# A change to a kernel

A Trainium2 kernel in Tile. Each change is traced through the code before it is run; then its result is given, and at the end why.

## The inputs

From the reference program:

~~~python
D_MODEL = 2048
BATCH = 1
SEQ = 256
DEPTH = 2
N_MEM = 256
N_MIXERS = 2
N_DIFF_LAYERS = (DEPTH + 1) // 2
N_MLA_LAYERS = DEPTH // 2
ROPE_THETA = 500000.0
Q_BLOCK = 128
EPS = 1e-6
DA_HEAD_DIM = 128
DA_HEADS = D_MODEL // (2 * DA_HEAD_DIM)
DA_ROT = DA_HEAD_DIM // 4
MLA_NOPE = 128
MLA_ROPE = 64
MLA_V = 128
MLA_HEADS = D_MODEL // MLA_V
MLA_Q_LORA = D_MODEL // 4
MLA_KV_LORA = D_MODEL // 4
CA_HEADS = 4
CA_HEAD_DIM = 128
D_FF = 4 * D_MODEL
kernel_name = "hybrid_diffattn_mla_memxattn_sqrelu"
_drawn_inputs = setup_inputs
def setup_inputs(seed: int = 0) -> dict:
    key = jax.random.key(seed)
    ks = jax.random.split(key, 22)
    D = D_MODEL
    return {
        "x": _normal(ks[0], (BATCH, SEQ, D), 1.0),
        "mem": _normal(ks[1], (BATCH, N_MEM, D), 1.0),
        "positions": jnp.broadcast_to(jnp.arange(SEQ, dtype=jnp.int32), (BATCH, SEQ)),
        "attn_norm": _gain(ks[2], (DEPTH, D)),
        "cross_norm": _gain(ks[3], (DEPTH, D)),
        "mlp_norm": _gain(ks[4], (DEPTH, D)),
        "mem_norm": _gain(ks[5], (D,)),
        "final_norm": _gain(ks[6], (D,)),
        "da_wqkv": _normal(ks[7], (N_DIFF_LAYERS, D, 3 * D), D ** -0.5),
        "da_lambda": _normal(ks[8], (N_DIFF_LAYERS, 4, DA_HEAD_DIM), 0.1),
        "da_subln": _gain(ks[9], (N_DIFF_LAYERS, 2 * DA_HEAD_DIM)),
        "da_wo": _normal(ks[10], (N_DIFF_LAYERS, D, D), D ** -0.5),
        "mla_wdown": _normal(ks[11], (N_MLA_LAYERS, D, MLA_Q_LORA + MLA_KV_LORA + MLA_ROPE), D ** -0.5),
        "mla_q_norm": _gain(ks[12], (N_MLA_LAYERS, MLA_Q_LORA)),
        "mla_kv_norm": _gain(ks[13], (N_MLA_LAYERS, MLA_KV_LORA)),
        "mla_wuq": _normal(ks[14], (N_MLA_LAYERS, MLA_Q_LORA, MLA_HEADS * (MLA_NOPE + MLA_ROPE)), MLA_Q_LORA ** -0.5),
        "mla_wukv": _normal(ks[15], (N_MLA_LAYERS, MLA_KV_LORA, MLA_HEADS * (MLA_NOPE + MLA_V)), MLA_KV_LORA ** -0.5),
        "mla_wo": _normal(ks[16], (N_MLA_LAYERS, MLA_HEADS * MLA_V, D), (MLA_HEADS * MLA_V) ** -0.5),
        "ca_wq": _normal(ks[17], (DEPTH, D, CA_HEADS * CA_HEAD_DIM), D ** -0.5),
        "ca_wkv": _normal(ks[18], (DEPTH, D, 2 * CA_HEADS * CA_HEAD_DIM), D ** -0.5),
        "ca_wo": _normal(ks[19], (DEPTH, CA_HEADS * CA_HEAD_DIM, D), (CA_HEADS * CA_HEAD_DIM) ** -0.5),
        "mlp_wup": _normal(ks[20], (DEPTH, D, D_FF), D ** -0.5),
        "mlp_wdown": _normal(ks[21], (DEPTH, D_FF, D), D_FF ** -0.5),
    }
def setup_inputs(seed=0):
    import zlib
    import numpy as np
    out = dict(_drawn_inputs(seed))
    spreads = {}
    factors = {'cross_norm': 8.0,
     'mlp_norm': 2.703,
     'mem_norm': 8.0,
     'final_norm': 2.789,
     'da_subln': 3.83,
     'mla_q_norm': 8.0,
     'mla_kv_norm': 8.0}
    for name, (base, spread) in spreads.items():
        noise = np.random.default_rng([zlib.crc32(name.encode()), seed]).standard_normal(out[name].shape)
        drawn = base * np.exp(spread * noise) if base else spread * noise
        out[name] = __import__('jax').numpy.asarray(drawn.astype(out[name].dtype))
    for name, factor in factors.items():
        out[name] = (out[name] * factor).astype(out[name].dtype)
    return out
~~~

## The kernel

This version passes the check below. Parts that the changes do not touch are left out, as marked.

~~~python
import math
from contextlib import ExitStack, nullcontext
import numpy as np
import concourse.bass as bass
import concourse.tile as tile
from concourse import mybir
from concourse._compat import with_exitstack
F32 = mybir.dt.float32
F32R = mybir.dt.float32r
I32 = mybir.dt.int32
U16 = mybir.dt.uint16
AF = mybir.ActivationFunctionType
ALU = mybir.AluOpType
AX = mybir.AxisListType
P = 128
D = 2048
S = 256
NT = 2
CH = 512
EPS = 1e-6
WARM = 9
RAWS = 7
MLP_BLOCKS = 8
LAST = MLP_BLOCKS - 1
SEVEN = (1, 2, 3, 4, 5, 6, 7)
SPREAD = {("p1", 1), ("p5", 1), ("p6", 0), ("p6", 1), ("p2", 0), ("p2", 1), ("p7", 1)}
EVS = 7
WEAVE = "A1", "A2", "A5", "A3", "A6 B1", "A7 B2", "A4", "B5", "B3", "B6", "B7", "B4"
# ... lines 29 to 34 stand in the diff
LAMBDA_INIT = 0.8 - 0.6 * math.exp(-0.3 * 0)
SC_DA = 1.0 / math.sqrt(128)
SC_MLA = 1.0 / math.sqrt(192)
SC_CA = 1.0 / math.sqrt(128)
DA_ROT, MLA_ROPE = 32, 64
NF = DA_ROT // 2 + MLA_ROPE // 2
G_ATTN, G_CROSS, G_MLP, G_MEM, G_Q, G_KV, G_SUB, NG = 0, 32, 64, 96, 112, 116, 120, 122
C_ID, C_MASK, C_FREQ, NC_ = 0, 128, 256, 256 + NF
@with_exitstack
def trunk(ctx, tc, x, xT, xT0, mem, memT, positions, gcols, gfinal, lam_vecs, consts, W, out):
    nc = tc.nc
    def pool(name, bufs, space=None):
        kw = {"space": space} if space else {}
        return ctx.enter_context(tc.tile_pool(name=name, bufs=bufs, **kw))
    keep = pool("keep", 1)
    wraw = pool("wraw", RAWS)
    whalf = pool("whalf", 4)
    units = pool("units", 12)
    work = pool("work", 2)
# ... lines 54 to 101 left out
    def need(tasks):
        for task in tasks:
            while not task.done:
# ... lines 105 to 107 left out
    class Held:
        def __init__(self, tile=None):
            self.held = tile
            self.tasks = []
# ... lines 112 to 117 left out
        def run(self, gen):
            self.tasks.append(Task(gen))
            return self
# ... lines 121 to 143 left out
    def behind(instruction):
        return tc.issue_after(instruction.ins) if instruction else nullcontext()
    def urgent():
        return tc.high_priority(offset=URGENT)
# ... lines 148 to 160 left out
    class split_pieces:
        def __init__(self, raw, n, pieces):
            self.raw, self.n, self.m, self.i = raw, n, n // pieces, 0
            self.halves = []
        def next(self, first=None):
            m, i = self.m, self.i
            at = i * m % (self.n // 2)
            if at == 0:
                self.halves.append([whalf.tile([P, 2 * CH], F32R, tag=tag, name=nm(tag)) for tag in ("whi", "wlo")])
            hi, lo = (w[:, at : at + m] for w in self.halves[-1])
# ... lines 171 to 178 left out
    def halves_of(raw, n=4 * CH, pieces=2):
# ... lines 180 to 182 left out
        return split.halves
    def split_rows(src, col):
        raw = raw_tile()
        load(raw, src)
        halves = []
        for k in range(4):
            if k % 2 == 0:
                halves.append([whalf.tile([P, 2 * CH], F32R, tag=tag, name=nm(tag)) for tag in ("whi", "wlo")])
            hi, lo = (w[:, k % 2 * CH : (k % 2 + 1) * CH] for w in halves[-1])
            r, gain = raw[:, k * CH : (k + 1) * CH], g[:, col + k : col + k + 1]
            cast = nc.scalar.activation(hi, r, AF.Copy, scale=gain)
            low = nc.vector.scalar_tensor_tensor(lo, r, gain, f32(hi), ALU.mult, ALU.subtract)
# ... lines 195 to 197 left out
        return halves
# ... lines 199 to 233 left out
    def matmul_chunk(acts, width=CH, turns=False, by_k=False):
        ps = [bank("mm") for _ in range(NT)]
# ... lines 236 to 238 left out
        def ready_unit(u):
            need(acts[u].tasks)
# ... lines 241 to 264 left out
    def transposed_chunk(act, dst, scales=None):
        ps = [bank("mm") for _ in range(2)]
        for h, (hi, lo) in enumerate(take()):
            need(act.tasks)
# ... lines 269 to 279 left out
        def task():
            for i in scales.tasks if scales else ():
                yield i
            for p in range(2):
                src = ps[p].rearrange("p (h t) -> p h t", t=S)
                if scales:
                    e = work.tile([P, 2, S], F32, tag="ev", name=nm("ks"), bufs=EVS)
                    nc.vector.tensor_tensor(e, src, scales.tile.unsqueeze(1).broadcast_to([P, 2, S]), ALU.mult)
                    src = e
                hi = dst[:, 0, 2 * p : 2 * p + 2, :]
                nc.scalar.copy(hi, src)
                nc.vector.tensor_tensor(dst[:, 1, 2 * p : 2 * p + 2, :], src, f32(hi), ALU.subtract)
            yield T_TURN + (0.7 if scales else 0.0)
        dst.run(task())
# ... lines 294 to 312 left out
    def scaled(src, cols, tmp=None):
        if tmp is None:
            tmp = work.tile([P, 4, P], F32, tag="ev", name=nm("xg"), bufs=EVS)
        nc.vector.tensor_tensor(tmp, src, cols.unsqueeze(2).broadcast_to([P, 4, P]), ALU.mult)
        return tmp
    def half_words(src):
        planes = work.tile([P, 2, CH], U16, tag="ev", name=nm("planes"), padded_shape=[P, 2, CH], bufs=EVS)
        nc.scalar.copy(planes, src.bitcast(U16).rearrange("p (w s) -> p s w", s=2))
        there = turned.tile([2 * P, CH], U16, tag="turned", name=nm("turned"))
        nc.gpsimd.dma_start(there.rearrange("(q s) w -> q s w", s=2), planes)
        return there
    def turned_by_dma(there):
        landed = work.tile([P, 4, 2 * P], U16, tag="ev", name=nm("landed"), bufs=EVS)
        tc.keep_in_program_order(nc.sync.dma_start_transpose(landed, there))
        return landed.bitcast(F32).rearrange("p k t -> p k t")
# ... lines 328 to 351 left out
    def transpose4(src, pt):
        for k in range(4):
            flip(pt[:, k * P : (k + 1) * P], src[:, k * P : (k + 1) * P])
        return pt.rearrange("p (k t) -> p k t", k=4)
    def given_unit(src, u, gcol, gains=None, loads=(), between=None):
        dst = Held(unit())
        gains = gains or (lambda i: g[:, gcol + i : gcol + i + 1])
        rows = raw_tile().rearrange("p (k t) -> p k t", t=S)
        for k in (0, 2):
            if loads:
                loads.pop(0)()
            load(rows[:, k : k + 2], src[:, 4 * u + k : 4 * u + k + 2, :])
        for k in range(4):
            if between and k % 2 == 0:
                between()
            given_tile(dst, k, rows[:, k], gains(4 * u + k))
# ... lines 368 to 371 left out
    def given_low(dst, k, raw, gain):
        nc.vector.scalar_tensor_tensor(dst[:, 1, k], raw, gain, f32(dst[:, 0, k]), ALU.mult, ALU.subtract)
    def sum_squares(acc, src, scale=1.0):
        junk = work.tile([P, CH], mybir.dt.bfloat16, tag="junk", name=nm("junk"), bufs=1)
        return nc.scalar.activation(junk[:, : src.shape[1]], src, AF.Square, scale=scale, accum_out=acc)
    def rsqrt_mean(ss, n, count, extra=None):
        r = small.tile([P, 4], F32, tag="rs", name=nm("rs"))
        nc.vector.tensor_scalar(r[:, :n], ss, 1.0 / count, EPS, ALU.mult, ALU.add)
        nc.gpsimd.tensor_tensor(r[:, :n], r[:, :n], mhalf.broadcast_to([P, n]), ALU.pow)
        return r
    def row_norm(ss, count):
        tot = small.tile([P, 1], F32, tag="tot", name=nm("tot"))
        nc.vector.tensor_reduce(tot, ss, AX.X, ALU.add)
        return rsqrt_mean(tot, 1, count)
    def times(r, c, keep_name):
        o = small.tile([P, 1], F32, tag="times", name=nm(keep_name))
        nc.vector.tensor_scalar(o, r, c, None, ALU.mult)
        return o
    class Stream:
        def __init__(self, gcol, sent=None):
# ... lines 392 to 394 left out
            self.ss = [small.tile([P, 4], F32, tag="ss", name=nm("ss"), bufs=6) for _ in range(NT)]
        def feed(self, c, t, ps):
            if c not in self.units:
                self.units[c] = Held(unit())
            xc = xs[t][:, c * CH : (c + 1) * CH]
            def task():
                sum_squares(self.ss[t][:, c : c + 1], xc)
                yield T_ADD
                pt = transpose4(xc, ps)
                split(self.units[c], t, scaled(pt, g[:, self.gcol + 4 * c : self.gcol + 4 * c + 4]))
                yield T_TURN
            def unscaled():
                if c in self.sent:
                    with urgent():
                        there = half_words(xc)
                    yield self.sent[c]
                    pt = turned_by_dma(there)
                    yield T_SENT + T_BACK - self.sent[c]
                else:
                    yield T_ADD
                    pt = transpose4(xc, ps)
                with behind(c == 2 and casts[-7]):
                    split(self.units[c], t, pt)
                sum_squares(self.ss[t][:, c : c + 1], xc)
                yield T_TURN
            self.units[c].run(task() if self.sent is None else unscaled())
        def norms(self):
            self.rstd = [row_norm(self.ss[t], D)[:, 0:1] for t in range(NT)]
        def scales(self, scale, tag):
            need([self.normed])
            return keep2(self.rstd, scale, tag)
        def done(self):
            def task():
                for c in range(4):
                    for i in self.units[c].tasks:
                        yield i
                self.norms()
                yield 0.0
            if self.sent is None:
                self.norms()
            else:
                self.normed = Task(task())
            return [self.units[c] for c in range(4)]
# ... lines 438 to 443 stand in the diff
            if key not in self.forms:
                self.forms[key] = Held(unit().rearrange("p a k (h t) -> p a (k h) t", t=P))
            return self.forms[key]
        def halves(self, key, x, src):
            f = self.form(key)
            hi = f[:, 0, 4 * x : 4 * x + 4]
            nc.scalar.copy(hi, src)
            nc.vector.tensor_tensor(f[:, 1, 4 * x : 4 * x + 4], src, f32(hi), ALU.subtract)
# ... lines 452 to 466 stand in the diff
            for x in range(2):
                a11, a12, a21, a22 = (self.raw[t][:, 8 * h + 4 * x : 8 * h + 4 * x + 4] for t in range(NT) for h in range(2))
                o, p, q, op = {
                    "s1": (a22, a21, a22, ALU.subtract), "s2": (a22, a22, a11, ALU.subtract),
                    "s4": (a12, a12, a22, ALU.add), "s3": (a21, a11, a21, ALU.subtract),
                }[key]
                nc.vector.tensor_tensor(o, p, q, op)
                self.halves(key, x, o)
                yield T_SUM
        def done(self):
            self.rstd = [row_norm(self.ss[t], D)[:, 0:1] for t in range(NT)]
            inputs = [k for t in range(NT) for h in range(2) for k in self.forms[t, h].tasks]
            for key in ("s1", "s2", "s4", "s3"):
                task = Task(self.sum_of(key, inputs))
                self.form(key).tasks.append(task)
                inputs = [task]
            return self
        def unit_of(self, u):
            return FormUnit(self, u)
    class FormUnit:
# ... lines 487 to 498 stand in the diff
        return e
    def rope(view, cos, sin, heads, half):
        a, b = view[:, :, 0:half], view[:, :, half : 2 * half]
        c = cos.unsqueeze(1).broadcast_to([P, heads, half])
        s = sin.unsqueeze(1).broadcast_to([P, heads, half])
        m = [work.tile([P, heads, half], F32, tag=f"rope{i}", name=nm("rope"), padded_shape=[P, 4, 32], bufs=1) for i in range(2)]
        n = [work.tile([P, heads, half], F32, tag=f"rope{i + 2}", name=nm("rope"), padded_shape=[P, 4, 32], bufs=1) for i in range(2)]
        e = nc.gpsimd
        e.tensor_tensor(m[0], a, c, ALU.mult)
        e.tensor_tensor(m[1], b, s, ALU.mult)
        e.tensor_tensor(n[0], b, c, ALU.mult)
        e.tensor_tensor(n[1], a, s, ALU.mult)
        e.tensor_tensor(a, m[0], m[1], ALU.subtract)
        e.tensor_tensor(b, n[0], n[1], ALU.add)
    def heads_T(ps, t, scale, dst, rot=None, spare=False, given=None, by_dma=False):
        def task():
            while given and not given():
                yield 0.5
            e = evacuate(ps, scale() if given else scale)
            if rot:
                cos, sin, heads, half = rot
                rope(e.rearrange("p (h d) -> p h d", h=heads), cos, sin, heads, half)
            if by_dma:
                yield T_ROT + (14.0 if given else -3.0) if rot else 0.2
                there = half_words(e)
                yield T_SHORT
                landed = turned_by_dma(there)
                yield T_LAND
                split(dst, t, landed)
                yield T_TURN
                return
            yield T_ROT if rot else T_EV
            b = ps
            if spare:
                b = yield from side_bank()
            split(dst, t, transpose4(e, b))
            if spare:
                give_back()
            yield T_TURN
        dst.run(task())
    def values(ps, t, scale, dst):
        hi = dst[:, 0, 2 * t : 2 * t + 2, :].rearrange("p a b -> p (a b)")
        lo = dst[:, 1, 2 * t : 2 * t + 2, :].rearrange("p a b -> p (a b)")
        nc.scalar.activation(hi, ps, AF.Copy, scale=scale)
        nc.vector.scalar_tensor_tensor(lo, ps, scale, f32(hi), ALU.mult, ALU.subtract)
    def val(v, half, kb, lo, n):
        return v[:, half, 2 * kb : 2 * kb + 2, :].rearrange("p a b -> p (a b)")[:, lo : lo + n]
    def softmax(sb, n, pr=None, scale=1.0):
# ... lines 547 to 552 left out
        if scale != 1.0:
            nc.vector.tensor_scalar(nmax[:, :n], nmax[:, :n], scale, None, ALU.mult)
# ... lines 555 to 562 left out
    def prob_T(src, n, pt=None):
        if pt is not None:
            for i in range(n):
                flip(pt[:, i * P : (i + 1) * P], src[:, i * P : (i + 1) * P])
        else:
            pt = src.rearrange("p k t -> p (k t)")
        o = raw_tile().bitcast(F32R)[:, : 2 * CH].rearrange("p (a c) -> p a c", a=2)
        nc.scalar.copy(o[:, 0, : n * P], pt[:, : n * P])
        nc.vector.tensor_tensor(o[:, 1, : n * P], pt[:, : n * P], f32(o[:, 0, : n * P]), ALU.subtract)
# ... lines 572 to 577 left out
    def scores(view, blocks, t, causal):
# ... lines 579 to 582 left out
        if causal:
            last = view[..., view.shape[-1] - P :]
            nc.vector.tensor_tensor(last, last, masks(len(blocks)), ALU.add)
    def masks(n):
        return mask.unsqueeze(1).broadcast_to([P, n, P])
    def attend4(score_pairs, inputs, v, dst, causal, scales=(1.0, 1.0), slack=0.0):
        pTs = [raw_tile().bitcast(F32R).rearrange("p (a b c d) -> p a b c d", a=2, b=2, c=2) for _ in range(2)]
        def probs(t, p, nk):
# ... lines 591 to 593 left out
            rows = pr.rearrange("p (h k) -> p h k", k=nk)
            if nk == P:
                view = sb.rearrange("p (h a k) -> p h a k", h=2, a=2)
                scores(view, [score_pairs(h, True) for h in heads], t, False)
                nc.vector.tensor_tensor(rows, view[:, :, 1], masks(2), ALU.add)
                nc.vector.tensor_tensor(rows, rows, view[:, :, 0], ALU.add)
# ... lines 600 to 603 left out
            nc.vector.tensor_tensor(rows, rows, rs[:, :2].unsqueeze(2).broadcast_to([P, 2, nk]), ALU.mult)
# ... lines 605 to 623 left out
        def result(p, po):
            hi = dst[:, 0, 2 * p : 2 * p + 2, :]
            src = po.rearrange("p (h q) -> p h q", h=2)
            with urgent():
# ... lines 628 to 630 left out
        def task():
            for i in inputs:
                yield i
            blocks = []
            for p in range(2):
                for t in range(NT):
                    blocks.append(Task(probs(t, p, P if causal and t == 0 else S)))
                    yield 1.3
            for b in blocks:
                yield b
            if causal:
                for p in range(2):
                    po = yield from side_bank()
                    for i in range(2):
                        for kb in range(2):
                            weighted(po, p, i, kb, PASSES, kb == 0, kb == 1)
                    result(p, po)
                    give_back()
                    yield 1.3
            else:
                pos_ = []
                for p in range(2):
                    pos_.append((yield from side_bank()))
                while not v():
                    yield 0.5
                for p in range(2):
                    for i in range(2):
                        weighted(pos_[p], p, i, 0, PASSES, i == 0, False)
                for p in range(2):
                    for passes in (PASSES[:2], PASSES[2:]):
                        for i in range(2):
                            weighted(pos_[p], p, i, 1, passes, False, passes == PASSES[2:] and i == 1)
                    result(p, pos_[p])
                    give_back()
            yield T_TURN
        dst.run(task())
    def attend_diff(q, k, v, dst, coef, subcols, slack=0.0, sent=False):
        def block(t, heads, out):
# ... lines 669 to 673 left out
            with urgent():
                pr, rs = softmax(sb, n)
                nc.vector.tensor_tensor(rs[:, :n], rs[:, :n], coef[:, :n], ALU.mult)
                a = work.tile([P, S], F32, tag="a", name=nm("a"))
                for i in range(len(heads)):
# ... lines 679 to 681 left out
                    nc.vector.tensor_scalar(ai, p1, rs[:, 2 * i + 1 : 2 * i + 2], None, ALU.mult)
                    nc.vector.scalar_tensor_tensor(ai, p0, rs[:, 2 * i : 2 * i + 1], ai, ALU.mult, ALU.add)
# ... lines 684 to 706 left out
        def normed(t, blocks, out):
# ... lines 708 to 710 left out
            ss = small.tile([P, 2], F32, tag="ss2", name=nm("ss2"))
            for h in range(2):
                sum_squares(ss[:, h : h + 1], po[:, h * S : (h + 1) * S])
            r = rsqrt_mean(ss, 2, S)
            os = work.tile([P, CH], F32, tag="ev", name=nm("os"), bufs=EVS)
            nc.vector.tensor_tensor(
                os.rearrange("p (h d) -> p h d", h=2), po.rearrange("p (h d) -> p h d", h=2),
                r[:, 0:2].unsqueeze(2).broadcast_to([P, 2, S]), ALU.mult,
            )
            if dst.part:
                yield T_NORM
                give_back()
                there = half_words(os)
                yield T_SHORT
                landed = turned_by_dma(there)
# ... lines 726 to 733 left out
        def task():
            for i in q.tasks + k.tasks:
                yield i
            out = [[], []]
            b0 = Task(block(0, (0, 1), out[0]))
            yield 4.0
            b1 = Task(block(1, (0,), out[1]))
            n0 = Task(normed(0, [b0], out[0]))
            yield 4.0
            b2 = Task(block(1, (1,), out[1]))
            yield Task(normed(1, [b1, b2], out[1]))
            yield n0
        dst.run(task())
    def plan_k(name, n, width=CH, start=0):
        plan.extend((name, start + i, width) for i in range(n))
    def plan_rows(name, g):
        plan.extend((name, 4 * c + g, CH) for c in range(4))
    def plan_cross(l):
        plan.extend(lambda u=u: split_rows(W[f"ca_wq{l}"][u], G_CROSS + 16 * l + 4 * u) for u in range(4))
        plan_k(f"ca_wkv{l}", 4, start=4)
        plan_k(f"ca_wo{l}", 4)
    def plan_mlp(l):
        plan.extend(j for line in mlp_lines[l][:2] for item in line for j in item.jobs)
    class Chunk:
        def __init__(self, l, kind, halves, c=0, open=True, close=True):
# ... lines 759 to 765 stand in the diff
            return [Item(self, u, [job]) for u, job in enumerate(self.all)]
    class Item:
        def __init__(self, of, u, jobs):
            self.of, self.u, self.jobs = of, u, jobs
            self.early = None
    class Seven:
        kind = "seven"
        ORDER = "p1 p1 p5 p5 p6 p3 p6 p3 p2 p7 p2 p7 p4 p4".split()
        A = {"p1": (0, 0), "p2": (0, 1), "p3": "s4", "p4": (1, 1), "p5": "s1", "p6": "s2", "p7": "s3"}
        def __init__(self, l, b):
            self.l, self.b = l, b
            self.raw = {}
            self.banks = {}
        def fetch(self, i, j, x, onto=None, home=None):
            src = W[f"mlp_wup{self.l}"][4 * (2 * self.b + j) + 2 * i + x]
            if onto is not None:
                tc.keep_in_program_order(nc.gpsimd.dma_start(onto, src, accum_op=ALU.add))
                return onto
# ... lines 784 to 786 left out
        def job(self, p, x):
            def add(o, q):
                nc.vector.tensor_tensor(o, o, q, ALU.add)
# ... lines 790 to 795 left out
            def run():
                r = self.raw
                if p in loads:
                    fetch()
                if p == "p1":
                    o = self.fetch(0, 0, x)
                    self.fetch(0, 0, x, r["t", x])
                elif p == "p5":
                    o = r["t", x]
                elif p == "p6":
                    o = r["t", x]
                    with behind(lows[-1]):
                        add(o, r[22, x])
                elif p == "p3":
                    o = r[22, x]
                    split = halves_of(o)
                    self.fetch(0, 1, x, o)
                    return split
                elif p == "p7":
                    o = r.pop((22, x))
                elif p == "p2":
                    o = r.pop((21, x))
                    with behind(lows[-1]):
                        add(r["t", x], o)
                else:
                    o = r.pop(("t", x))
                return halves_of(o)
            if p in loads:
                run.fetch = fetch
            return run
# ... lines 826 to 828 left out
        def products(self, a, u, copied, out):
            p, x = u
            form = a.form(self.A[p])
            need(form.tasks)
# ... lines 833 to 836 left out
            for h, (hi, lo) in enumerate(take()):
                for k in range(2):
                    kk = 4 * x + 2 * h + k
                    wh, wl = (w[:, k * CH : (k + 1) * CH] for w in (hi, lo))
                    mmul(o, form[:, 0, kk], wh, kk == 0 and on == p, False, on != p)
                    mmul(o, form[:, 0, kk], wl, False, False, on != p)
                    mmul(o, form[:, 1, kk], wh, False, kk == 7, on != p)
# ... lines 844 to 854 left out
            elif p == "p2":
                nc.vector.tensor_tensor(c["p1"], o, c["p1"], ALU.add)
# ... lines 857 to 862 left out
    class Pair:
# ... lines 864 to 866 left out
        ADDS = {
            "p1": ((0, 0, ALU.add),), "p5": ((1, 1, ALU.add),), "p6": ((0, 1, ALU.subtract),), "p3": ((0, 1, ALU.add),),
            "p7": ((1, 1, ALU.subtract), (1, 0, ALU.add)), "p2": ((0, 0, ALU.add),), "p4": ((1, 0, ALU.add),),
        }
        def __init__(self, name, first, step, cols, forms):
            self.name, self.first, self.stride, self.cols, self.forms = name, first, step, cols, forms
# ... lines 873 to 878 left out
        def source(self, key):
            at = 12 if key == "t" else key
            return W[self.name][self.first + self.stride * self.cols[at % 10 - 1] + at // 10 - 1]
# ... lines 882 to 887 left out
        def step(self, p):
            o, key = self.STEP[p]
            assert p == "p1" or p in self.splits
            tc.keep_in_program_order(nc.gpsimd.dma_start(self.raw[o], self.source(key), accum_op=ALU.add))
            self.steps.append(p)
        def job(self, p):
            def run():
                for key in self.FETCH.get(p, ()):
                    self.fetch(key)
                before = {"p5": ["p1"], "p6": ["p1", "p5"], "p7": ["p3"], "p4": ["p1", "p5", "p6"]}.get(p, [])
                assert all(i in self.steps for i in before)
                self.splits.append(p)
                return halves_of(self.raw[self.SPLIT[p]])
            return run
# ... lines 902 to 910 left out
        def sums(self, inputs):
            pair = [unit().rearrange("p a k (h t) -> p a (k h) t", t=P) for _ in range(2)]
            for i, key in enumerate(("s1", "s2", "s4", "s3")):
                form = Held(pair[i // 2][:, :, 4 * (i % 2) : 4 * (i % 2) + 4])
                self.forms[key] = form
                inputs = [Task(self.sum_of(key, form, inputs))]
                form.tasks += inputs
        def sum_of(self, key, form, inputs):
            for task in inputs:
                yield task
            a11, a12, a21, a22 = (self.parts[t, c] for t in range(NT) for c in range(2))
            o, p, q, op = {
                "s1": (a22, a21, a22, ALU.subtract), "s2": (a22, a22, a11, ALU.subtract),
                "s4": (a12, a12, a22, ALU.add), "s3": (a21, a11, a21, ALU.subtract),
            }[key]
            nc.vector.tensor_tensor(o, p, q, op)
            nc.scalar.copy(form.tile[:, 0], o)
            nc.vector.tensor_tensor(form.tile[:, 1], o, f32(form.tile[:, 0]), ALU.subtract)
            yield T_SUM
        def products(self, inputs, p, landed=None):
            where = Seven.A[p]
            if p in ("p1", "p2", "p4"):
                t, c = where
                need(inputs[c].tasks[t : t + 1] if landed else inputs[c].tasks)
                act = lambda half, kk: inputs[c].get(half, kk, t)
            else:
                form = self.forms[where]
                need(form.tasks)
                act = lambda half, kk: form.tile[:, half, kk]
            if p == "p4" and self.by_sides:
                weights = take()
                ((row, j, op),) = self.ADDS[p]
                col = self.cols[j]
                for side in range(2):
# ... lines 945 to 950 left out
                    xc = xs[row][:, col * CH + side * S : col * CH + (side + 1) * S]
                    with urgent():
                        added.append(nc.vector.tensor_tensor(xc, xc, o, op))
# ... lines 954 to 968 left out
            for t, j, op in self.ADDS[p]:
                c = self.cols[j]
                xc = xs[t][:, c * CH : (c + 1) * CH]
                with urgent(), behind(added and p == "p7" and added[-1]):
                    summed = nc.vector.tensor_tensor(xc, xc, o, op)
                if p == "p4":
                    added.append(summed)
# ... lines 976 to 985 left out
    def mlp_line(l):
# ... lines 987 to 1001 left out
        for item in seven:
# ... lines 1003 to 1008 left out
            while owed and rest:
                of, u = rest[0].of, rest[0].u
                if of.kind == "down" and usable.get(of.halves[u], math.inf) > now:
                    break
                if of.kind == "up" and u == 3:
                    usable[of.halves[0]] = now + 6
# ... lines 1015 to 1023 left out
        forms = {}
        pairs = {k: Pair(f"mlp_wdown{l}", 8 * LAST, 2, c, forms) for k, c in (("A", (0, 1)), ("B", (2, 3)))}
# ... lines 1026 to 1039 left out
        put(0, lambda hid: pairs["A"].sums([k for c in range(2) for k in hid[LAST, c].tasks]))
# ... lines 1041 to 1050 left out
    forms = {}
    da_pairs = {k: Pair("da_wo", 0, 4, cols, forms) for k, cols in (("A", (0, 1)), ("B", (2, 3)))}
# ... lines 1053 to 1089 left out
    rows = ahead[:, 16 : 16 + 4 * S].rearrange("p (k t) -> p k t", t=S)
    load(rows[:, 1], xT[:, 1, :])
    load_first(2, nc.sync)
    load_first(3, nc.sync)
    load(rows[:, 2:], xT[:, 2:4, :])
# ... lines 1095 to 1106 left out
    with tc.manual_schedule(engines={mybir.EngineType.Activation, mybir.EngineType.DVE}):
        pieces = split_pieces(first, 4 * CH, 4)
        ready.append(pieces.halves)
        for k in range(4):
            if k == 0:
                pieces.next(lambda: nc.scalar.activation(acts[0][:, 0, 0], rows[:, 0], AF.Copy, scale=first_gain(0)))
                given_low(acts[0], 0, rows[:, 0], first_gain(0))
                given_tile(acts[0], 1, rows[:, 1], first_gain(1))
            else:
                pieces.next()
                if k > 1:
                    given_tile(acts[0], k, rows[:, k], first_gain(k))
        for u in range(1, 4):
# ... lines 1120 to 1124 left out
            ready.append(pieces.halves)
# ... lines 1126 to 1146 left out
    def x_pieces(at, n):
        for t, c in [(t, c) for t in range(NT) for c in range(4)][at : at + n]:
            xc = xs[t][:, c * CH : (c + 1) * CH]
            load(xc, x[t * P : (t + 1) * P, c * CH : (c + 1) * CH])
            sum_squares(norm.ss[t][:, c : c + 1], xc)
    def first_norm():
        x_pieces(6, 2)
        norm.rstd = [row_norm(norm.ss[t], D)[:, 0:1] for t in range(NT)]
# ... lines 1155 to 1160 left out
    def tables():
        nc.vector.tensor_copy(posf, pos)
        for t in range(NT):
            nc.vector.tensor_scalar(ang[:, t], const[:, C_FREQ : C_FREQ + NF], posf[:, t : t + 1], None, ALU.mult)
        MAGIC = 1.5 * 2.0**23
        PI_LE = 3.1415925
        nc.vector.tensor_scalar(turn, ang, 1.0 / (2.0 * math.pi), MAGIC, ALU.mult, ALU.add)
        nc.vector.tensor_scalar(turn, turn, MAGIC, None, ALU.subtract)
        for part in (6.28125, 0.0019350051879882812, 2.0 * math.pi - 6.28125 - 0.0019350051879882812):
            nc.vector.scalar_tensor_tensor(ang, turn, -part, ang, ALU.mult, ALU.add)
        nc.vector.tensor_scalar(ang, ang, PI_LE, -PI_LE, ALU.min, ALU.max)
        nc.scalar.activation(sin, ang, AF.Sin)
        nc.vector.tensor_scalar(turn, ang, math.pi / 2.0, -2.0 * math.pi, ALU.is_gt, ALU.mult)
        nc.vector.scalar_tensor_tensor(ang, ang, math.pi / 2.0, turn, ALU.add, ALU.add)
# ... lines 1175 to 1177 left out
        nc.vector.tensor_tensor(lp, lv[:, :, 0, :], lv[:, :, 1, :], ALU.mult)
        nc.vector.tensor_reduce(ls, lp, AX.X, ALU.add)
# ... lines 1180 to 1182 left out
        nc.vector.tensor_scalar(coef[:, 1:2], coef[:, 1:2], -LAMBDA_INIT, None, ALU.add)
        nc.vector.tensor_copy(coef[:, 3:4], coef[:, 1:2])
        for i in range(2):
            nc.vector.tensor_scalar(gsub[:, 2 * i : 2 * i + 2], g[:, G_SUB : G_SUB + 2], 1.0 - LAMBDA_INIT, None, ALU.mult)
# ... lines 1187 to 1189 left out
    def mem_norm():
        for t in range(NT):
            ss = small.tile([P, 4], F32, tag="ss", name=nm("ss"), bufs=6)
            for c in range(4):
                mt = work.tile([P, CH], F32, tag="ev", name=nm("memrow"), padded_shape=[P, 4 * P], bufs=EVS)
                load(mt, mem[t * P : (t + 1) * P, c * CH : (c + 1) * CH])
                sum_squares(ss[:, c : c + 1], mt)
            r = row_norm(ss, D)
# ... lines 1198 to 1200 left out
    def keep2(rs, scale, tag):
        o = []
        for t in range(NT):
            k = small.tile([P, 1], F32, tag=tag, name=nm(tag), bufs=4)
            nc.vector.tensor_scalar(k, rs[t], scale, None, ALU.mult)
# ... lines 1206 to 1209 left out
        ps = matmul_chunk(m)
# ... lines 1211 to 1213 left out
    def mem_values(m):
        mv = unit()
        ps = matmul_chunk(m, turns=True)
        for t in range(NT):
            with urgent():
# ... lines 1219 to 1237 left out
    def attention(project, attend, mid, gcol, pairs=()):
# ... lines 1239 to 1242 left out
        for gi in range(4):
# ... lines 1244 to 1248 left out
            if pairs and gi == 2:
                pairs["A"].sums([k for i in first for k in i.tasks])
# ... lines 1251 to 1261 left out
    def cross(l, norm, m, mk):
        a = norm.done()
        q = Held(unit())
        ps = matmul_chunk(a)
# ... lines 1266 to 1270 left out
        attend4(
            lambda h, first: whole(q, mk, h, S), q.tasks + mk.tasks,
# ... lines 1273 to 1276 left out
    def mlp(l, norm, gnext):
# ... lines 1278 to 1283 left out
        turning = {}
        def out(b, c, t, src, r, wait):
# ... lines 1286 to 1288 left out
            def task():
                nc.scalar.activation(r, src, AF.Relu, scale=rstd[t])
                nc.scalar.activation(r, r, AF.Square)
                if b < LAST and (b, c) != (0, 1):
                    mine = [half_words(r), None]
                    if b == 0:
                        yield T_STORE
                        mine[1] = turned_by_dma(mine[0])
                        yield T_LAND - 5.0
                        split_landed(dst, t, mine[1])
                        yield T_DMA
                        return
                    if (c, t) == (0, 1):
                        yield T_BATCH + (10.0 if b == LAST - 1 else 0.0)
                        for other in turning.pop(b):
                            other[1] = turned_by_dma(other[0])
                        yield T_STORE - T_BATCH
                        mine[1] = turned_by_dma(mine[0])
                    else:
                        turning.setdefault(b, []).append(mine)
                        while mine[1] is None:
                            yield 0.7
                    yield T_LAND
                    split_landed(dst, t, mine[1])
                    yield T_DMA
                    return
                yield wait
                pt = yield from side_bank()
                pt = transpose4(r, pt)
                if b < LAST or (t, c) != (1, 0):
                    split(dst, t, pt)
                if b == LAST:
                    pair.keep(t, c, pt)
                yield T_TURN
                give_back()
            dst.run(task())
        def finish_chunk(of, ps, landed):
            for t in range(NT):
                if of.kind == "up":
                    r = work.tile([P, CH], F32, tag="ev", name=nm("ev"), bufs=EVS)
                    out(*of.halves[0], t, ps[t], r, T_SQ)
                else:
                    add_residual(t, of.c, ps[t])
                    if landed:
# ... lines 1333 to 1339 stand in the diff
                of = item.of
                if item.early:
                    item.early(hid)
                if isinstance(of, Seven):
                    of.products(
                        a, item.u, copied,
                        lambda t, c, src, r, b=of.b: out(b, c, t, src, r, T_SQ + 7.0),
                    )
                    continue
                if isinstance(of, Pair):
                    of.products([hid[LAST, c] for c in range(2)], item.u, landed)
                    continue
                n = len(of.all)
                if item.u == 0:
                    if of.open:
                        sums[of.kind, of.c] = [bank("mm") for _ in range(NT)]
                    chunk["acts"] = acts_of(of)
                act = chunk["acts"][item.u]
                need(act.tasks)
                for h, (hi, lo) in enumerate(take()):
                    for t in range(NT):
                        unit_part(sums[of.kind, of.c][t], act, h, hi, lo, t, of.open and item.u == 0, of.close and item.u == n - 1)
                if item.u == n - 1 and of.close:
                    finish_chunk(of, sums.pop((of.kind, of.c)), landed)
# ... lines 1364 to 1366 left out
        run(line)
        def last(nxt):
            left = {(c, t): 1 for c in range(4) for t in range(NT)}
            for item in end:
                if isinstance(item.of, Pair):
                    for t, j, _ in Pair.ADDS[item.u]:
                        left[item.of.cols[j], t] += 1
# ... lines 1374 to 1382 left out
            run(end, landed)
# ... lines 1384 to 1407 left out
        ps = matmul_chunk(acts)
# ... lines 1409 to 1428 left out
    def latent_piece(es, at, ps, lo, n):
        for t in range(NT):
            with urgent():
                nc.scalar.activation(es[t][:, at : at + n], ps[t][:, lo : lo + n], AF.Copy, scale=rk[t])
    def latent(es, gcol, sent=False):
        dst = Held(unit())
        rs = []
        def task(t):
            if sent:
                with urgent():
                    there = half_words(es[t])
                yield T_EV + T_HOME
                landed = turned_by_dma(there)
                yield T_HOME + 1.0
                split(dst, t, scaled(landed, g[:, gcol : gcol + 4], landed))
                yield T_TURN
                return
            yield T_EV
            b = yield from side_bank()
            split(dst, t, scaled(transpose4(es[t], b), g[:, gcol : gcol + 4]))
            give_back()
            yield T_TURN
        for t in range(NT):
            ss = small.tile([P, 1], F32, tag="ssl", name=nm("ssl"))
            with urgent():
                sum_squares(ss, es[t])
                rs.append(rsqrt_mean(ss, 1, CH)[:, 0:1])
            dst.run(task(t))
# ... lines 1457 to 1460 left out
    ps = matmul_chunk(acts, LAT)
    latent_piece(eq, 0, ps, 0, LAT)
    ps = matmul_chunk(acts, LAT)
# ... lines 1464 to 1467 left out
    ps = matmul_chunk(acts, 320)
# ... lines 1469 to 1478 left out
    def keys_along_columns():
        yield T_EV + T_TURN + 3.0
        b = yield from side_bank()
        for t in range(NT):
            flip(b[:, t * P : (t + 1) * P], rkv[t][:, 0:1].broadcast_to([P, P]))
# ... lines 1484 to 1503 left out
    def project_latent(gi):
        if gi == 0:
            key_scales.run(keys_along_columns())
            krope.run(shared_key())
# ... lines 1508 to 1513 left out
        ps = matmul_chunk([ckv])
# ... lines 1515 to 1518 left out
    def rotary_queries(gi):
        both = unit().rearrange("p a k t -> p (a k) t")
        ps = matmul_chunk([cq])
        rows = [work.tile([P, 2, 4, 64], F32, tag="ev", name=nm("ev"), bufs=EVS) for _ in range(NT)]
        for t in range(NT):
            nc.scalar.copy(rows[t].rearrange("p g h d -> p (g h d)"), ps[t])
        def turned_rows(i, ahead):
            for task in ahead:
                yield task
            for t in range(NT):
                rope(rows[t][:, i], cos[:, t, hd:], sin[:, t, hd:], 4, hm)
            yield T_ROT
        def rotated(i, qr, roped):
            yield roped
            es = []
            for t in range(NT):
                e = work.tile([P, 4, P], F32, tag="ev", name=nm("ev"), bufs=EVS)
                o = rows[t][:, i]
# ... lines 1537 to 1539 left out
            if gi + i:
                sent = [half_words(e.rearrange("p h d -> p (h d)")) for e in es]
                yield T_SHORT + T_EV
                es = [turned_by_dma(there) for there in sent]
# ... lines 1544 to 1557 left out
        for i in range(2):
            qr = Held(both[:, 4 * i : 4 * i + 4])
            ahead = [Task(turned_rows(i, ahead))]
            qr.run(rotated(i, qr, ahead[0]))
# ... lines 1562 to 1566 left out
    def attend_latent(held, o):
        qr, q, k, v = held
        attend4(
# ... lines 1570 to 1572 left out
            qr.tasks + q.tasks + k.tasks + krope.tasks, v, o, True, rq, slacks.pop(0),
# ... lines 1574 to 1579 left out
    ss = [small.tile([P, 4], F32, tag="ss", name=nm("ss"), bufs=6) for _ in range(NT)]
# ... lines 1581 to 1585 left out
    def scaled_out(t, c, queue=nc.sync):
# ... lines 1587 to 1590 left out
        else:
            nc.vector.scalar_tensor_tensor(y, y, rs[t], gf[:, cc], ALU.mult, ALU.mult)
        queue.dma_start(out[t * P : (t + 1) * P, cc], y)
    def finish(c, t, ps, side=None):
# ... lines 1595 to 1597 left out
        if side == 0:
            assert n == 3
            with urgent():
                s = small.tile([P, 1], F32, tag="tot", name=nm("left"))
                sum_squares(s, xs[t][:, of], 1.0 / math.sqrt(D))
                nc.vector.tensor_tensor(part[t], part[t], s, ALU.add)
            return
        done[t].add(c)
        with urgent():
            squared = sum_squares(ss[t][:, n : n + 1], xs[t][:, of], 1.0 / math.sqrt(D))
            if n == 2:
                nc.vector.tensor_reduce(part[t], ss[t][:, :3], AX.X, ALU.add)
                means.append(nc.vector.tensor_scalar(part[t], part[t], EPS, None, ALU.add))
        if (t, c) in weighted:
            weighted[t, c].tensor_tensor(xs[t][:, cc], xs[t][:, cc], gf[:, cc], ALU.mult)
        if n < 3:
            return
        with urgent():
            r = small.tile([P, 1], F32, tag="times", name=nm("rf"))
            total = nc.vector.tensor_tensor(r, ss[t][:, 3:4], part[t], ALU.add)
# ... lines 1618 to 1624 left out
            with behind(added[-1]), behind(means[1]), behind(squared):
                scaled_out(0, 3)
            with behind(total):
# ... lines 1628 to 1631 left out
def _pack(w, cols=None, width=CH):
    if cols is not None:
        w = w[:, cols]
# ... lines 1635 to 1640 left out
def _layout(i):
# ... lines 1642 to 1653 left out
    a["gfinal"] = np.ascontiguousarray(np.broadcast_to(f["final_norm"][None, :], (P, D)))
    a["lam_vecs"] = np.ascontiguousarray(np.broadcast_to(f["da_lambda"][0][None], (P, 4, P)))
# ... lines 1656 to 1663 left out
    cols = np.concatenate([np.arange(m * D + gi * CH, m * D + (gi + 1) * CH) for gi in range(4) for m in range(3)])
    w["da_wqkv"] = _pack(f["da_wqkv"][0], cols)
# ... lines 1666 to 1676 left out
    for l in range(2):
# ... lines 1678 to 1680 left out
        w[f"mlp_wup{l}"] = _pack(f["mlp_wup"][l])
# ... lines 1682 to 1701 left out
~~~

## The check

Each version is built for the chip and then run in the instruction-level simulator with its race detector on. The run must end, and the outputs must be finite and agree with the reference within bounds. A version can fail by a data race, a semaphore race, a deadlock, NaN or inf, wrong values, a read of memory that it has not written, or a refusal by the build. The simulator fills memory that was never written with NaN and refuses most reads of bytes that still belong to an earlier tile. Tile gives a tile its slot at its first write; tiles of one tag take their slots in the order in which the code first writes them, while other ready work may be reordered; a deadlock over slots is found when the kernel is built.

## Change 1, to the kernel above

~~~diff
--- before.py
+++ after.py
@@ -29,6 +29,8 @@
 CLOSING = "u A1 u A2 B1 u A5 B2 u B5 u A6 u A3 B6 u B3 u A7 A4 u B7 u B4"
 T_EV, T_TURN, T_ROT, T_SM, T_SQ, T_ADD, T_NORM, T_SUM, T_BATCH, T_STORE, T_LAND, T_DMA, T_SHORT = 2.6, 2.6, 12.0, 6.5, 4.4, 2.2, 7.2, 3.0, 17.0, 22.0, 7.0, 8.0, 11.0
 URGENT = 250
+UP_ORDER = 0, 2, 3, 1
+UP_SENT = {0: ((1, 1), (2, 0)), 1: ((3, 0), (3, 1))}
 SENT = {0: 7.0, 1: 7.0, 2: 4.0}
 T_PART, T_JOIN, T_SENT, T_BACK, T_HOME = 5.0, 4.6, 7.0, 5.0, 3.5
 NEG = -1.0e30
@@ -438,6 +440,7 @@
     class Forms(Stream):
         def __init__(self, gcol):
             super().__init__(gcol)
+            self.turning = {}
             self.raw = [raw_tile().rearrange("p (k t) -> p k t", t=P) for _ in range(NT)]
             self.forms = {}
         def form(self, key):
@@ -452,15 +455,25 @@
         def feed(self, c, t, ps):
             xc = xs[t][:, c * CH : (c + 1) * CH]
             def task():
-                sum_squares(self.ss[t][:, c : c + 1], xc)
-                yield T_ADD
-                pt = transpose4(xc, ps)
+                if c in UP_SENT:
+                    with urgent():
+                        there = half_words(xc)
+                    yield T_SENT
+                    pt = turned_by_dma(there)
+                    yield T_BACK
+                else:
+                    yield T_ADD
+                    pt = transpose4(xc, ps)
                 rows = self.raw[t][:, 4 * c : 4 * c + 4]
                 cols = g[:, self.gcol + 4 * c : self.gcol + 4 * c + 4]
-                nc.vector.tensor_tensor(rows, pt, cols.unsqueeze(2).broadcast_to([P, 4, P]), ALU.mult)
-                self.halves((t, c // 2), c % 2, rows)
+                with urgent() if c in UP_SENT else nullcontext():
+                    with behind(c in UP_SENT and summed[UP_SENT[c][t]]):
+                        nc.vector.tensor_tensor(rows, pt, cols.unsqueeze(2).broadcast_to([P, 4, P]), ALU.mult)
+                    self.halves((t, c // 2), c % 2, rows)
+                sum_squares(self.ss[t][:, c : c + 1], xc)
                 yield T_TURN
-            self.form((t, c // 2)).run(task())
+            form = self.form((t, c // 2)).run(task())
+            self.turning[t, c] = form.tasks[-1]
         def sum_of(self, key, inputs):
             for task in inputs:
                 yield task
@@ -487,12 +500,13 @@
         def __init__(self, forms, u):
             self.tiles = [forms.form((t, u // 2)) for t in range(NT)]
             self.at = 4 * (u % 2)
-            self.tasks = [k for f in self.tiles for k in f.tasks]
+            self.tasks = [forms.turning[t, u] for t in range(NT)]
         def get(self, half, kk, t):
             return self.tiles[t][:, half, self.at + kk]
+    summed = {}
     def add_residual(t, c, ps):
         xc = xs[t][:, c * CH : (c + 1) * CH]
-        nc.vector.tensor_tensor(xc, xc, ps, ALU.add)
+        summed[c, t] = nc.vector.tensor_tensor(xc, xc, ps, ALU.add)
     def evacuate(ps, scale):
         e = work.tile([P, CH], F32, tag="ev", name=nm("ev"), bufs=EVS)
         nc.scalar.activation(e[:, : ps.shape[1]], ps, AF.Copy, scale=scale)
@@ -759,7 +773,7 @@
             self.kind, self.halves, self.c, self.open, self.close = kind, halves, c, open, close
             if kind == "up":
                 ((b, h),) = halves
-                self.all = [(f"mlp_wup{l}", 4 * (2 * b + h) + u, CH) for u in range(4)]
+                self.all = [(f"mlp_wup{l}", 4 * (2 * b + h) + u, CH) for u in UP_ORDER]
             else:
                 self.all = [(f"mlp_wdown{l}", 8 * b + 2 * c + h, CH) for b, h in halves]
         def items(self):
@@ -1333,7 +1347,7 @@
                         landed(of.c, t, ps[t], True)
         def acts_of(of):
             if of.kind == "up":
-                return [a.unit_of(u) for u in range(4)]
+                return [a.unit_of(u) for u in UP_ORDER]
             return [hid[k] for k in of.halves]
         def run(line, landed=None):
             for item in line:
~~~

### Trace

1. The diff, in order.
 - New constants: `UP_ORDER = 0, 2, 3, 1` and `UP_SENT`, keyed by chunk, with one (chunk, t) pair per row tile.
 - `Forms.__init__` gains the dict `self.turning`.
 - `Forms.feed`: chunks 0 and 1 go through `half_words` and `turned_by_dma` (tags "ev" and "turned"). Chunks 2 and 3 still use `transpose4` into bank `ps`. The multiply into `self.raw` is queued behind an entry of `summed` for chunks 0 and 1. `sum_squares` into `self.ss[t]` (tag "ss", bufs 6) moves from the first statement to the last. Each task is recorded in `turning`.
 - `FormUnit.tasks` becomes the two tasks of that chunk alone.
 - `add_residual` records its instruction in `summed[c, t]`.
 - `Chunk.all` and `acts_of` both iterate `UP_ORDER`.

2. Does the new order pair the wrong weights with the wrong activations? Position 1 of `self.all` is weight block `4 * (2 * b + h) + 2`, and position 1 of `acts_of` is `a.unit_of(2)`. Position 3 gives block +1 and `unit_of(1)`. Start and stop go by position: `of.open and item.u == 0` opens at unit 0 and `item.u == n - 1` closes at unit 1. The pairs agree for all four positions and the sum over the contraction is complete, so this closes.

3. Does the narrower `FormUnit.tasks` miss a writer? `unit_of(1)` has tiles `form((t, 0))`, `at = 4`, and reads slots 4 to 7. `halves((t, 0), 1, rows)` writes `f[:, 0, 4:8]` and `f[:, 1, 4:8]` inside task `turning[t, 1]`. Unit 0's slots 0 to 3 come from `turning[t, 0]`. Each unit waits on exactly the tasks that write its slots. `turning[t, c] = form.tasks[-1]` is taken right after `run` appends the task, and `run` returns `self`, so the entry is the right one.

4. Are the operands of the sent path legal? `half_words` takes `xc`, [128, 512] F32, as U16 planes [128, 2, 512] in "ev", stores them to `there` [256, 512], and the transposing DMA lands [128, 4, 256] U16, which bitcasts to [128, 4, 128] F32. The transpose has a 2-byte dtype, an SBUF destination and is issued from `nc.sync`, as the Trainium skill's page on DMA requires. `pt` then has the shape [128, 4, 128] of `rows` and of the broadcast `cols`. The multiply is now an all-SBUF VectorE operation. Legal.

5. Is there a read of `xc` after something else changed it? `half_words(xc)` and the later `sum_squares` both read the value left by `add_residual(c, t, ps)`. The next writer printed for that chunk is the MLP's own residual addition, traced later. The value is the same, so only the place of the read in the code's order matters.

6. Does `summed[UP_SENT[c][t]]` exist when looked up? Chunk 0 asks for (1,1) and (2,0); chunk 1 asks for (3,0) and (3,1). In cross attention's output projection, the plan has `plan_k(f"ca_wo{l}", 4)`: one unit per chunk, so 2 row tiles x 4 k x 3 passes = 24 matmuls of 512 columns, about 0.216 us each by the Trainium skill's page on TensorE, or 5.2 us. The sent wait is 7.0 + 5.0 = 12 us. Chunk 0 resumes after chunk 2 closes at +10.4; chunk 1 resumes at +12, after chunk 3 closes at +10.4. On these modelled times the entries exist. How the clock resumes tasks lies in lines left out. The edges point backward to already traced VectorE instructions, so they add no cycle by themselves.

7. Slot pressure on "ev": four `planes` and four `landed` tiles pass through 7 slots. A `planes` slot frees after its store to DRAM, which waits on nothing later. The `landed` slot frees after the multiply, which is queued behind an earlier residual addition. No cycle follows from printed lines.

8. Who writes `self.ss[t]` before its first read? The reader is unchanged: `def done(self):` begins with `self.rstd = [row_norm(self.ss[t], D)[:, 0:1] for t in range(NT)]`. It asks for no task first; only the `sum_of` tasks below it wait on `inputs`. `row_norm` does `nc.vector.tensor_reduce(tot, ss, AX.X, ALU.add)` over all four columns. Before the change, each task's first statement was `sum_squares(self.ss[t][:, c : c + 1], xc)`, ahead of any `yield`, so starting the task was enough. `Stream.done` relies on the same property when `sent is None`, and for its late-squaring form it builds `self.normed` as a task that waits for all chunks. `Forms.done` has no such wait.

9. Columns at the time `done` is called, with chunk 3 closing at time 0. Chunk 0 closed at -15.6 and resumed at about -3.6: column 0 is written. Chunk 2 closed at -5.2 and resumed after 2.2: column 2 is written. Chunk 1 closed at -10.4 and is due at +1.6: column 1 is not yet traced. Chunk 3 yields `T_ADD` = 2.2 first and is due at +2.2: column 3 is not yet traced.

10. Could something advance the tasks between the last feed and `done`? `plan_cross` ends with `ca_wo` and the next weights in the printed plan functions are the MLP's; the MLP's first products need `a`. The call to `done` is in lines left out, and a wait there cannot be excluded, but the former code needed none. If none stands there, `tensor_reduce` is traced before the writers of columns 1 and 3, and dependency tracking orders those writes after the read.

11. What that read meets: tag "ss" rotates over 6 slots, and a slot is obtained at the first write, here column 0. Columns 1 and 3 hold bytes never written by this tile: NaN, or bytes of an earlier "ss" tile, which the simulator refuses.

12. Ranking: orders, shapes, units and edges close. The moved `sum_squares` against the unguarded `done` is the only fault, and it does not depend on engine timing once the code order is fixed. The forecast is a refused read of unwritten columns of `ss`, ahead of any NaN reaching an output. The remaining doubt is an unseen wait before `done`.

Verdict before the run: it reads memory that it has not written, or goes out of bounds (chance of passing: 21 in 100).

### Result

The version read memory that it had not written, or went out of bounds.

~~~text
RuntimeError: Attempt to read data for sbuf tensor ss_901_4269 (id: 819) accessed memory that's potentially conflicting with
  - ss_4_113 (line 397, id: 19)
~~~

## Trying a fix

Steps 8 to 11 found it. The reader is ss_901_4269; the conflicting earlier "ss" tile is ss_4_113, to which line 397 and id 19 belong. The deferred `sum_squares` must again precede the first `yield`, because `Forms.done` reduces all columns unguarded.

~~~diff
--- before.py
+++ after.py
@@ -456,4 +456,5 @@
             xc = xs[t][:, c * CH : (c + 1) * CH]
             def task():
+                sum_squares(self.ss[t][:, c : c + 1], xc)
                 if c in UP_SENT:
                     with urgent():
@@ -471,5 +472,4 @@
                         nc.vector.tensor_tensor(rows, pt, cols.unsqueeze(2).broadcast_to([P, 4, P]), ALU.mult)
                     self.halves((t, c // 2), c % 2, rows)
-                sum_squares(self.ss[t][:, c : c + 1], xc)
                 yield T_TURN
             form = self.form((t, c // 2)).run(task())
~~~

All four columns of both `ss` tiles are again written before any `yield`, as in the passing kernel, so `row_norm` follows its writers. No tile or slot is added, and the sent transposes, narrowed tasks and `UP_ORDER` stay. The failing run reached a simulated read, so the build had accepted the slots and the `summed` lookups. A value error or race in the sent path, hidden until now, is the remaining risk, a small one. Chance of passing: 88 in 100.

The patched version passed the check.

The run confirms that writing the squares before any `yield` ends the refused read; the patched version was not run on a chip. The patch cures the fault and gives up the change's late squares. "must again precede the first `yield`" is too strong: a wait in `Forms.done` could also order the reduction; the patch returns to the code order on which the passing kernel relied. "The reader is ss_901_4269" is loose: that is the tile being read, and the message names no reading instruction. That a new `Task` runs to its first `yield` rests on left-out lines.

## Why change 1 failed

The deciding rule fits the code and the message: a reader is ordered only after writes traced before it. The tile has its slot from its first write, so a column still unwritten can hold another tile's bytes.

Before the change, the place of `sum_squares` ahead of every `yield` protected the reduction; no wait did.

A chip would be harmed too (not run): by the code, stale sums enter `rstd`, and the late squares follow the read.

The trace in hindsight. The trace's forecast was right, and steps 8 and 9 decided it. The numbers recount: 24 matmuls, about 5.2 us per chunk, a 12 us sent wait, and resumption at -3.6, +1.6 and +2.2.

Step 10 rested on left-out lines, a possible wait before `done`; the failing run settles that none protected the read. Step 11's two alternatives are settled as well: the bytes belonged to an earlier "ss" tile. The message names no column, and the patched version moves all four squares, so the runs do not show by themselves that only columns 1 and 3 were late; that rests on step 9's modelled times.

The patched version keeps the unit order, the narrower `tasks` and the `summed` edges, so steps 2, 3 and 6 stand in the simulator.

To carry over. When a write moves below a `yield` in a generator task, find each reader of that buffer and check that it waits for the task or is otherwise traced after the write; starting the task no longer guarantees that the write is traced before the read.
